# Two-layer modulated trunk with long convolution, short convolution and gated feed-forward blocks

A Trainium2 kernel in Tile, and a series of changes to it. Each change is traced through the code, then its result is given.

The kernel keeps 256 tokens on the free axis and 2048 features as 16 column blocks of 128 partitions, and runs a Python list of segments in order. Weights arrive by `nc.sync` DMA as `raw` chunks, are split by ScalarE and VectorE into `hi` and `lo` float32r parts, and feed three matmuls per product into PSUM; `next_chunk` emits chunks two ahead of the one in use. The modulation vectors are VectorE dot products taken from `mod_list`, paced by a `credit` that each emitted chunk adds to and by explicit calls that force progress. Activations, filter spectra and hidden blocks rotate through 31 four-KiB `slot` buffers, with smaller rings `t1`, `t2`, `raw`, `hi`, `lo` and `ps`. The framework derives all semaphores from reads and writes in code order, and a tile's buffer passes on after its last access.

## The inputs

The reference program's inputs, by name, type and shape:

~~~text
x: float32 [1, 256, 2048]
c: float32 [1, 2048]
ctx: float32 [1, 256, 2048]
c_ctx: float32 [2048]
norm1_g: float32 [2, 2048]
norm2_g: float32 [2, 2048]
w_mod: float32 [2, 2048, 12288]
b_mod: float32 [2, 12288]
ffn_w_gate: float32 [2, 2048, 5632]
ffn_w_up: float32 [2, 2048, 5632]
ffn_w_down: float32 [2, 5632, 2048]
hy_w_in: float32 [1, 2048, 6144]
hy_b_in: float32 [1, 6144]
hy_short_w: float32 [1, 3, 6144]
hy_short_b: float32 [1, 6144]
hy_f_w1: float32 [1, 33, 64]
hy_f_b1: float32 [1, 64]
hy_f_w2: float32 [1, 64, 64]
hy_f_b2: float32 [1, 64]
hy_f_w3: float32 [1, 64, 64]
hy_f_b3: float32 [1, 64]
hy_f_w4: float32 [1, 64, 4096]
hy_f_freq: float32 [1, 64]
hy_skip: float32 [1, 2048]
hy_w_out: float32 [1, 2048, 2048]
hy_b_out: float32 [1, 2048]
sc_w_in: float32 [1, 2048, 6144]
sc_conv_w: float32 [1, 3, 2048]
sc_w_out: float32 [1, 2048, 2048]
at_w_qkv: float32 [0, 2048, 3072]
at_q_g: float32 [0, 128]
at_k_g: float32 [0, 128]
at_w_o: float32 [0, 2048, 2048]
final_g: float32 [2048]
~~~

## The kernel

This version passes the check below.

~~~python
import math
from contextlib import ExitStack
import numpy as np
import concourse.bass as bass
import concourse.tile as tile
from concourse import mybir
from concourse.masks import make_identity
from concourse._compat import with_exitstack
F32 = mybir.dt.float32
F32R = mybir.dt.float32r
I32 = mybir.dt.int32
AF = mybir.ActivationFunctionType
ALU = mybir.AluOpType
P = 128
D = 2048
KT = D // P
T = 256
FF = 5632
NFA, NFB = 24, 20
G = 4
EPS = 1e-6
L_EMB = 33
L_ORD = 64
KB1 = 8
RSQRT_MAGIC = float(0x5F3759DF)
ROUND_MAGIC = 12582912.0
PI2_1 = 6.28125
PI2_2 = 0.0019350051879882812
PI2_3 = 2.0 * math.pi - PI2_1 - PI2_2
_VEC = [
    ("n1g", 2 * KT), ("n2g", 2 * KT), ("bmod", 2 * 6 * KT), ("hbin", 3 * KT),
    ("hsw", 9 * KT), ("hsb", 3 * KT), ("hbo", KT), ("scw", 3 * KT), ("fg", KT),
]
NV = sum(n for _, n in _VEC)
VOFF = {}
_o = 0
for _n, _c in _VEC:
    VOFF[_n] = _o
    _o += _c
class Seg:
    def __init__(self, fn, chunks=(), mods=0.0):
        self.fn, self.chunks, self.mods = fn, list(chunks), mods
@with_exitstack
def trunk_kernel(ctx: ExitStack, tc: tile.TileContext, A, out):
    nc = tc.nc
    cst = ctx.enter_context(tc.tile_pool(name="cst", bufs=1))
    rawp = ctx.enter_context(tc.tile_pool(name="rawp", bufs=5))
    hilo = ctx.enter_context(tc.tile_pool(name="hilo", bufs=3))
    slot = ctx.enter_context(tc.tile_pool(name="slot", bufs=31))
    tmp = ctx.enter_context(tc.tile_pool(name="tmp", bufs=6))
    psp = ctx.enter_context(tc.tile_pool(name="psp", bufs=8, space=bass.MemoryType.PSUM))
    uid = [0]
    def nm(s):
        uid[0] += 1
        return f"{s}_{uid[0]}"
    def S(shape, dt=F32, name="s"):
        return slot.tile(shape, dt, tag="slot", name=nm(name))
    def t1(name="t1", dt=F32):
        return tmp.tile([P, T], dt, tag="t1", name=nm(name))
    def t2(name="t2", dt=F32):
        return tmp.tile([P, 512], dt, tag="t2", name=nm(name), bufs=4)
    def ps(name="ps"):
        return psp.tile([P, 512], F32, tag="ps", name=nm(name))
    cb = cst.tile([P, D], F32, name="cb")
    nc.sync.dma_start(out=cb, in_=A["c"].partition_broadcast(P))
    vec = cst.tile([P, NV], F32, name="vec")
    nc.sync.dma_start(out=vec, in_=A["vecs"])
    def V(name, i=0, n=1):
        o = VOFF[name] + i
        return vec[:, o:o + n]
    zT = cst.tile([L_EMB, T], F32, name="zT")
    nc.sync.dma_start(out=zT, in_=A["k_zT"])
    fw1 = cst.tile([L_EMB, L_ORD], F32, name="fw1")
    nc.sync.dma_start(out=fw1, in_=A["hy_f_w1"][0])
    fw2 = cst.tile([L_ORD, L_ORD], F32, name="fw2")
    nc.sync.dma_start(out=fw2, in_=A["hy_f_w2"][0])
    fw3 = cst.tile([L_ORD, L_ORD], F32, name="fw3")
    nc.sync.dma_start(out=fw3, in_=A["hy_f_w3"][0])
    fcol = cst.tile([L_ORD, 4], F32, name="fcol")
    nc.sync.dma_start(out=fcol, in_=A["f_cols"])
    nc.scalar.activation(out=cb, in_=cb, func=AF.Silu)
    ones = cst.tile([P, P], F32, name="ones")
    nc.gpsimd.memset(ones, 1.0)
    ident = cst.tile([P, P], F32, name="ident")
    make_identity(nc, ident)
    mask0 = cst.tile([P, 1], F32, name="mask0")
    nc.gpsimd.memset(mask0, 1.0)
    nc.gpsimd.memset(mask0[0:1, :], 0.0)
    NU = 4
    upad = []
    for i in range(NU):
        u = cst.tile([P, T + 2], F32, name=f"upad{i}")
        nc.gpsimd.memset(u, 0.0)
        upad.append(u)
    ucount = [0]
    def next_upad():
        ucount[0] += 1
        return upad[ucount[0] % NU]
    macc, mval, msc = {}, {}, {}
    for l in range(2):
        for m in range(6):
            macc[l, m] = cst.tile([P, KT, 2], F32, name=f"macc{l}_{m}")
            mval[l, m] = cst.tile([P, KT], F32, name=f"mval{l}_{m}")
            if m in (1, 4):
                msc[l, m] = cst.tile([P, KT], F32, name=f"msc{l}_{m}")
    def mod_finish(l, m, k0, k1):
        v = mval[l, m][:, k0:k1]
        nc.vector.tensor_tensor(out=v, in0=macc[l, m][:, k0:k1, 0], in1=macc[l, m][:, k0:k1, 1], op=ALU.add)
        nc.vector.tensor_tensor(out=v, in0=v, in1=V("bmod", (l * 6 + m) * KT + k0, k1 - k0), op=ALU.add)
        if m in (1, 4):
            g = V("n1g" if m == 1 else "n2g", l * KT + k0, k1 - k0)
            nc.vector.scalar_tensor_tensor(out=msc[l, m][:, k0:k1], in0=v, scalar=1.0, in1=g, op0=ALU.add, op1=ALU.mult)
    mod_list = []
    for kb in range(4):
        for m in (1, 0):
            for kt in range(4 * kb, 4 * kb + 4):
                for h in range(2):
                    fin = (kt == 4 * kb + 3 and h == 1)
                    mod_list.append((0, m, kt, h, (4 * kb, 4 * kb + 4) if fin else None))
    for l, m in ((0, 2), (0, 4), (0, 3), (0, 5), (1, 1), (1, 0), (1, 2), (1, 4), (1, 3), (1, 5)):
        for kt in range(KT):
            for h in range(2):
                mod_list.append((l, m, kt, h, (0, KT) if (kt == KT - 1 and h == 1) else None))
    mod_pos = [0]
    def emit_mods(n):
        for _ in range(n):
            if mod_pos[0] >= len(mod_list):
                return
            l, m, kt, h, fin = mod_list[mod_pos[0]]
            mod_pos[0] += 1
            r = rawp.tile([P, 1024], F32, tag="raw", name=nm("mraw"))
            nc.sync.dma_start(out=r, in_=A["wm"][l, m, kt, h])
            nc.vector.scalar_tensor_tensor(
                out=r, in0=r, scalar=1.0, in1=cb[:, h * 1024:(h + 1) * 1024],
                op0=ALU.mult, op1=ALU.mult, accum_out=macc[l, m][:, kt, h:h + 1])
            if fin:
                mod_finish(l, m, *fin)
    def mods_through(n):
        emit_mods(max(0, n - mod_pos[0]))
    def need_mods(*lm):
        mods_through(1 + max(i for i, e in enumerate(mod_list) if e[:2] == lm))
    def split(dst_hi, dst_lo, src):
        nc.scalar.copy(out=dst_hi, in_=src)
        nc.vector.tensor_tensor(out=dst_lo, in0=src, in1=dst_hi.bitcast(F32), op=ALU.subtract)
    stream, spos, semit, ready = [], [0], [0], {}
    LA = 2
    credit = [0.0]
    def emit_chunk(i):
        ap, mods = stream[i]
        r = rawp.tile([P, 1024], F32, tag="raw", name=nm("wraw"))
        nc.sync.dma_start(out=r, in_=ap)
        hi = hilo.tile([P, 1024], F32R, tag="hi", name=nm("whi"))
        lo = hilo.tile([P, 1024], F32R, tag="lo", name=nm("wlo"))
        split(hi, lo, r)
        ready[i] = (hi, lo)
        credit[0] += mods
        n = int(credit[0])
        credit[0] -= n
        emit_mods(n)
    def next_chunk():
        i = spos[0]
        spos[0] += 1
        while semit[0] < min(i + LA + 1, len(stream)):
            emit_chunk(semit[0])
            semit[0] += 1
        return ready.pop(i)
    def lin(pss, rhs, k0, k1, start, stop):
        for kc in range(k0, k1, 2):
            hi, lo = next_chunk()
            for kk in range(2):
                xh, xl = rhs(kc + kk)
                for n in range(G):
                    o = pss[n][:, 0:T]
                    c0 = kk * 512 + n * P
                    wh, wl = hi[:, c0:c0 + P], lo[:, c0:c0 + P]
                    st = start and kc == k0 and kk == 0
                    sp = stop and kc + 2 >= k1 and kk == 1
                    nc.tensor.matmul(o, wh, xh, start=st, stop=False)
                    nc.tensor.matmul(o, wh, xl, start=False, stop=False)
                    nc.tensor.matmul(o, wl, xh, start=False, stop=sp)
    def rstd_from(psum_sum):
        v = cst.tile([P, T], F32, tag="rs_v", name=nm("rs_v"))
        nc.vector.tensor_scalar(out=v, in0=psum_sum, scalar1=1.0 / D, scalar2=EPS, op0=ALU.mult, op1=ALU.add)
        y = cst.tile([P, T], F32, tag="rs_y", name=nm("rs_y"))
        q = t1("rsq")
        nc.vector.tensor_scalar(out=q.bitcast(I32), in0=v.bitcast(I32), scalar1=1, scalar2=None, op0=ALU.logical_shift_right)
        nc.vector.tensor_scalar(out=y.bitcast(I32), in0=q.bitcast(I32), scalar1=-1.0, scalar2=RSQRT_MAGIC, op0=ALU.mult, op1=ALU.add)
        for _ in range(3):
            a = t1("rsa")
            nc.vector.tensor_tensor(out=a, in0=y, in1=y, op=ALU.mult)
            b = t1("rsb")
            nc.vector.scalar_tensor_tensor(out=b, in0=a, scalar=-0.5, in1=v, op0=ALU.mult, op1=ALU.mult)
            nc.vector.scalar_tensor_tensor(out=y, in0=b, scalar=1.5, in1=y, op0=ALU.add, op1=ALU.mult)
        return y
    class Acc:
        def __init__(self):
            self.t = None
        def add(self, x):
            sq = t1("sq")
            nc.scalar.activation(out=sq, in_=x, func=AF.Square)
            if self.t is None:
                self.t = cst.tile([P, T], F32, tag="ssacc", name=nm("ssacc"))
                nc.vector.tensor_copy(out=self.t, in_=sq)
            else:
                nc.vector.tensor_tensor(out=self.t, in0=self.t, in1=sq, op=ALU.add)
        def rstd(self):
            p = ps("pss")
            nc.tensor.matmul(p[:, 0:T], ones, self.t, start=True, stop=True)
            return rstd_from(p[:, 0:T])
    def act_tiles():
        hs = [S([P, 4, T], F32R, "ah") for _ in range(4)]
        ls = [S([P, 4, T], F32R, "al") for _ in range(4)]
        return hs, ls
    def getter(hs, ls):
        return lambda k: (hs[k // 4][:, k % 4, :], ls[k // 4][:, k % 4, :])
    def make_a(acts, kb, xt, u, rstd, l, first):
        sc, sh = (1, 0) if first else (4, 3)
        nc.vector.tensor_tensor(out=u, in0=xt, in1=rstd.unsqueeze(1).to_broadcast([P, 4, T]), op=ALU.mult)
        for j in range(4):
            kt = 4 * kb + j
            nc.scalar.activation(out=u[:, j, :], in_=u[:, j, :], func=AF.Identity,
                                 scale=msc[l, sc][:, kt:kt + 1], bias=mval[l, sh][:, kt:kt + 1])
        split(acts[0][kb], acts[1][kb], u)
    x0 = []
    for kb in range(4):
        xt = S([P, 4, T], F32, "xin")
        nc.sync.dma_start(out=xt, in_=A["xT"][:, 4 * kb:4 * kb + 4, :])
        x0.append(xt)
    def sin_layer(pre, bcol):
        y = tmp.tile([L_ORD, T], F32, tag="t1", name=nm("fy"))
        nc.vector.tensor_scalar(out=y, in0=pre, scalar1=fcol[:, bcol:bcol + 1], scalar2=fcol[:, 3:4], op0=ALU.add, op1=ALU.mult)
        k = tmp.tile([L_ORD, T], F32, tag="t1", name=nm("fk"))
        nc.vector.tensor_scalar(out=k, in0=y, scalar1=1.0 / (2 * math.pi), scalar2=ROUND_MAGIC, op0=ALU.mult, op1=ALU.add)
        nc.vector.tensor_scalar(out=k, in0=k, scalar1=-ROUND_MAGIC, scalar2=None, op0=ALU.add)
        for c in (PI2_1, PI2_2, PI2_3):
            nc.vector.scalar_tensor_tensor(out=y, in0=k, scalar=-c, in1=y, op0=ALU.mult, op1=ALU.add)
        nc.vector.tensor_scalar(out=y, in0=y, scalar1=3.1415925, scalar2=-3.1415925, op0=ALU.min, op1=ALU.max)
        h = cst.tile([L_ORD, T], F32, tag="fh", name=nm("fh"), bufs=1)
        nc.scalar.activation(out=h, in_=y, func=AF.Sin)
        return h
    p = ps("pf")
    nc.tensor.matmul(p[:L_ORD, :T], fw1, zT, start=True, stop=True)
    hd = sin_layer(p[:L_ORD, :T], 0)
    for w, bc in ((fw2, 1), (fw3, 2)):
        p = ps("pf")
        nc.tensor.matmul(p[:L_ORD, :T], w, hd, start=True, stop=True)
        hd = sin_layer(p[:L_ORD, :T], bc)
    pss0 = ps("pss0")
    for kb in range(4):
        sq = S([P, 4, T], F32, "sq0")
        nc.scalar.activation(out=sq, in_=x0[kb], func=AF.Square)
        for j in range(4):
            nc.tensor.matmul(pss0[:, 0:T], ones, sq[:, j, :], start=(kb == 0 and j == 0), stop=(kb == 3 and j == 3))
    rstd0 = rstd_from(pss0[:, 0:T])
    def load_dft(ap, pool_hi, pool_lo):
        r = rawp.tile([P, 1024], F32, tag="raw", name=nm("draw"))
        nc.sync.dma_start(out=r, in_=ap)
        split(pool_hi, pool_lo, r)
    kd = S([P, 1024], F32, "kd")
    nc.sync.dma_start(out=kd, in_=A["k_kd"])
    m_hi, m_lo = S([P, 1024], F32R, "mh"), S([P, 1024], F32R, "ml")
    Kb = []
    def filter_block(b):
        w4 = S([L_ORD, 2, 512], F32, "w4")
        nc.sync.dma_start(out=w4, in_=A["w4"][b])
        dec = S([P, 2, 512], F32, "dec")
        nc.sync.dma_start(out=dec, in_=A["k_decay"][b])
        sk = tmp.tile([1, 512], F32, tag="t2", name=nm("skip"), bufs=4)
        nc.sync.dma_start(out=sk, in_=A["hy_skip"][0:1, b * 512:(b + 1) * 512])
        hl = {}
        for t in range(2):
            pf, pb = ps("pkf"), ps("pkb")
            nc.tensor.matmul(pf, hd[:, t * P:(t + 1) * P], w4[:, 0, :], start=True, stop=True)
            nc.tensor.matmul(pb, hd[:, t * P:(t + 1) * P], w4[:, 1, :], start=True, stop=True)
            kf, kb = t2("kf"), t2("kb")
            nc.vector.tensor_tensor(out=kf, in0=pf, in1=dec[:, t, :], op=ALU.mult)
            if t == 0:
                nc.vector.scalar_tensor_tensor(out=kb, in0=pb, scalar=mask0, in1=dec[:, t, :], op0=ALU.mult, op1=ALU.mult)
            else:
                nc.vector.tensor_tensor(out=kb, in0=pb, in1=dec[:, t, :], op=ALU.mult)
            for which, op in ((0, ALU.add), (1, ALU.subtract)):
                if t == 0:
                    hl[which] = S([P, 2, 512], F32, "kfil")
                c = hl[which][:, t, :]
                nc.gpsimd.tensor_tensor(out=c, in0=kf, in1=kb, op=op)
                if which == 0 and t == 0:
                    nc.gpsimd.tensor_tensor(out=c[0:1, :], in0=c[0:1, :], in1=sk, op=ALU.add)
        res = []
        for which in range(2):
            kt = S([P, 2, 512], F32, "Kspec")
            for j in range(2):
                pk = ps("pk")
                for t in range(2):
                    c0 = which * 512 + t * 256 + j * P
                    nc.tensor.matmul(pk, kd[:, c0:c0 + P], hl[which][:, t, :], start=(t == 0), stop=(t == 1))
                nc.scalar.activation(out=kt[:, j, :], in_=pk, func=AF.Copy, scale=1.0 / T)
            res.append(kt)
        Kb.append(res)
    acts0 = act_tiles()
    for b in range(4):
        filter_block(b)
        mods_through(8 * (b + 1))
    load_dft(A["k_m"], m_hi, m_lo)
    mods_through(32)
    for kb in range(KB1 // 4):
        make_a(acts0, kb, x0[kb], x0[kb], rstd0, 0, True)
    segs = []
    X = {}
    def four_ps():
        return [ps() for _ in range(G)]
    a0 = getter(*acts0)
    part = {}
    def win_chunks(g, c0, c1):
        return [A["hw_in"][g, c] for c in range(c0, c1)]
    def stage1(g):
        def run():
            pss = four_ps()
            lin(pss, a0, 0, KB1, True, True)
            pt = S([P, 4, T], F32, "part")
            for n in range(G):
                nc.scalar.activation(out=pt[:, n, :], in_=pss[n][:, 0:T], func=AF.Identity, bias=V("hbin", g * 4 + n))
            part[g] = pt
        return run
    s1_groups = []
    for b in range(4):
        s1_groups += [4 + b, 8 + b]
    for g in s1_groups:
        segs.append(Seg(stage1(g), win_chunks(g, 0, KB1 // 2), mods=1.0))
    def finish_acts():
        mods_through(64)
        for kb in range(KB1 // 4, 4):
            make_a(acts0, kb, x0[kb], x0[kb], rstd0, 0, True)
    segs.insert(len(segs) - 1, Seg(finish_acts))
    def conv(u, out_ap, w, b_ap):
        c = t1("cv")
        if b_ap is None:
            nc.scalar.activation(out=c, in_=u[:, 1:T + 1], func=AF.Copy, scale=w(1))
        else:
            nc.scalar.activation(out=c, in_=u[:, 1:T + 1], func=AF.Identity, scale=w(1), bias=b_ap)
        c2 = t1("cv2")
        nc.vector.scalar_tensor_tensor(out=c2, in0=u[:, 0:T], scalar=w(0), in1=c, op0=ALU.mult, op1=ALU.add)
        nc.vector.scalar_tensor_tensor(out=out_ap, in0=u[:, 2:T + 2], scalar=w(2), in1=c2, op0=ALU.mult, op1=ALU.add)
    def hconv(u, out_ap, tix):
        conv(u, out_ap, lambda j: V("hsw", j * 48 + tix), V("hsb", tix))
    x1c, x0c, vx, vT, Y, Z0 = {}, {}, {}, {}, {}, {}
    def stage2_part(g, dst):
        def run():
            pss = four_ps()
            lin(pss, a0, KB1, KT, True, True)
            pt = part.pop(g)
            o = S([P, 4, T], F32, "x1c") if dst is x1c else S([P, 4, T], F32, "vx")
            for n in range(G):
                u = next_upad()
                nc.vector.tensor_tensor(out=u[:, 1:T + 1], in0=pss[n][:, 0:T], in1=pt[:, n, :], op=ALU.add)
                hconv(u, o[:, n, :], g * 4 + n)
                if dst is vx:
                    nc.vector.tensor_tensor(out=o[:, n, :], in0=o[:, n, :], in1=x1c[g - 8][:, n, :], op=ALU.mult)
            dst[g % 4] = o
        return run
    def stage2_x0(g):
        def run():
            pss = four_ps()
            lin(pss, a0, 0, KT, True, True)
            o = S([P, 4, T], F32, "x0c")
            for n in range(G):
                u = next_upad()
                nc.scalar.activation(out=u[:, 1:T + 1], in_=pss[n][:, 0:T], func=AF.Identity, bias=V("hbin", g * 4 + n))
                hconv(u, o[:, n, :], g * 4 + n)
            x0c[g] = o
        return run
    def seg_T(b):
        def run():
            h, l = S([P, 2, 512], F32R, "vTh"), S([P, 2, 512], F32R, "vTl")
            for t in range(2):
                pt = ps("pT")
                for n in range(G):
                    nc.tensor.transpose(out=pt[:, n * P:(n + 1) * P], in_=vx[b][:, n, t * P:(t + 1) * P], identity=ident)
                split(h[:, t, :], l[:, t, :], pt)
            vT[b] = (h, l)
        return run
    def seg_D(b):
        def run():
            h, l = vT.pop(b)
            U = []
            for f in range(4):
                pu = ps("pU")
                which, j = f // 2, f % 2
                for t in range(2):
                    c0 = which * 512 + t * 256 + j * P
                    wh, wl = m_hi[:, c0:c0 + P], m_lo[:, c0:c0 + P]
                    nc.tensor.matmul(pu, wh, h[:, t, :], start=(t == 0), stop=False)
                    nc.tensor.matmul(pu, wh, l[:, t, :], start=False, stop=False)
                    nc.tensor.matmul(pu, wl, h[:, t, :], start=False, stop=(t == 1))
                U.append(pu)
            Kc, Ks = Kb[b]
            yh = [S([P, 2, 512], F32R, "Yh") for _ in range(2)]
            yl = [S([P, 2, 512], F32R, "Yl") for _ in range(2)]
            for j in range(2):
                for which in range(2):
                    a, c = t2("ym"), t2("yn")
                    k1, k2 = (Kc, Ks) if which == 0 else (Ks, Kc)
                    nc.vector.tensor_tensor(out=a, in0=U[j], in1=k1[:, j, :], op=ALU.mult)
                    nc.vector.tensor_tensor(out=c, in0=U[2 + j], in1=k2[:, j, :], op=ALU.mult)
                    nc.gpsimd.tensor_tensor(out=a, in0=a, in1=c, op=ALU.subtract if which == 0 else ALU.add)
                    split(yh[which][:, j, :], yl[which][:, j, :], a)
            Y[b] = (yh, yl)
        return run
    def seg_I(b):
        def run():
            yh, yl = Y.pop(b)
            z = S([P, 4, T], F32, "z")
            for n in range(G):
                pz = ps("pz")
                o = pz[:, 0:T]
                i = 0
                for which in range(2):
                    for j in range(2):
                        c0 = which * 512 + j * 256
                        mh, ml = m_hi[:, c0:c0 + 256], m_lo[:, c0:c0 + 256]
                        wh = yh[which][:, j, n * P:(n + 1) * P]
                        wl = yl[which][:, j, n * P:(n + 1) * P]
                        nc.tensor.matmul(o, wh, mh, start=(i == 0), stop=False)
                        nc.tensor.matmul(o, wh, ml, start=False, stop=False)
                        nc.tensor.matmul(o, wl, mh, start=False, stop=(i == 3))
                        i += 1
                nc.vector.tensor_tensor(out=z[:, n, :], in0=o, in1=x0c[b][:, n, :], op=ALU.mult)
            zh, zl = S([P, 4, T], F32R, "zh"), S([P, 4, T], F32R, "zl")
            split(zh, zl, z)
            Z0[b] = (zh, zl)
        return run
    HM = 1.0
    for b in range(4):
        def sx1(b=b):
            return Seg(stage2_part(4 + b, x1c), win_chunks(4 + b, KB1 // 2, KT // 2), mods=HM)
        def sv(b=b):
            return Seg(stage2_part(8 + b, vx), win_chunks(8 + b, KB1 // 2, KT // 2), mods=HM)
        def sx0(b=b):
            return Seg(stage2_x0(b), win_chunks(b, 0, KT // 2), mods=HM)
        segs.append(sx1())
        if b > 0:
            segs.append(Seg(seg_D(b - 1)))
        segs.append(sv())
        if b > 0:
            segs.append(Seg(seg_I(b - 1)))
        segs.append(sx0())
        segs.append(Seg(seg_T(b)))
    xres = []
    def load_xres():
        need_mods(0, 2)
        for kb in range(4):
            xt = S([P, 4, T], F32, "xres")
            nc.sync.dma_start(out=xt, in_=A["xT"][:, 4 * kb:4 * kb + 4, :])
            xres.append(xt)
        for kt in range(KT):
            gb = cst.tile([P, 1], F32, tag="gb", name=nm("gb"), bufs=4)
            nc.vector.tensor_tensor(out=gb, in0=mval[0, 2][:, kt:kt + 1], in1=V("hbo", kt), op=ALU.mult)
            xa = xres[kt // 4][:, kt % 4, :]
            nc.scalar.activation(out=xa, in_=xa, func=AF.Identity, bias=gb)
    segs.append(Seg(load_xres))
    def z0(k):
        zh, zl = Z0[k // 4]
        return zh[:, k % 4, :], zl[:, k % 4, :]
    acc_box = {}
    def resid(pss, ng, l, gate, key):
        for n in range(G):
            kt = ng * 4 + n
            xa = xres[kt // 4][:, kt % 4, :]
            nc.vector.scalar_tensor_tensor(out=xa, in0=pss[n][:, 0:T], scalar=mval[l, gate][:, kt:kt + 1], in1=xa,
                                           op0=ALU.mult, op1=ALU.add)
            if key is not None:
                acc_box.setdefault(key, Acc()).add(xa)
    def wout_seg(name, ng, ks, rhs, l, gate, key, nk, box, mods):
        k0, k1 = ks
        def run():
            if k0 == 0:
                box[ng] = four_ps()
            lin(box[ng], rhs, k0, k1, k0 == 0, k1 == nk)
            if k1 == nk:
                need_mods(l, gate)
                resid(box.pop(ng), ng, l, gate, key)
        return Seg(run, [A[name][ng, c] for c in range(k0 // 2, k1 // 2)], mods)
    box0 = {}
    def w0(ng, ks):
        return wout_seg("hw_out", ng, ks, z0, 0, 2, "n2_0", KT, box0, HM)
    segs.append(w0(0, (0, 8)))
    segs.append(Seg(seg_D(3)))
    segs.append(w0(0, (8, 12)))
    segs.append(Seg(seg_I(3)))
    segs.append(w0(0, (12, 16)))
    for ng in range(1, 4):
        segs.append(w0(ng, (0, 16)))
    def norm_seg(l, first, key, store):
        def run():
            need_mods(l, 1 if first else 4)
            need_mods(l, 0 if first else 3)
            r = acc_box[key].rstd()
            acts = act_tiles()
            for kb in range(4):
                make_a(acts, kb, xres[kb], S([P, 4, T], F32, "an"), r, l, first)
            store["a"] = getter(*acts)
        return Seg(run)
    def ffn(l, key_in, key_out, mods):
        st = {}
        H = {}
        segs.append(norm_seg(l, False, key_in, st))
        def gu(g):
            def run():
                pss = four_ps()
                lin(pss, st["a"], 0, KT, True, True)
                if g % 2 == 0:
                    H[g // 2] = (S([P, 4, T], F32R, "hh"), S([P, 4, T], F32R, "hl"))
                hh, hl = H[g // 2]
                c = (g % 2) * 2
                ht = t2("ht")
                for j in range(2):
                    sg = t1("sg")
                    nc.scalar.activation(out=sg, in_=pss[j][:, 0:T], func=AF.Silu)
                    nc.vector.tensor_tensor(out=ht[:, j * T:(j + 1) * T], in0=pss[2 + j][:, 0:T], in1=sg, op=ALU.mult)
                split(hh[:, c:c + 2, :], hl[:, c:c + 2, :], ht.rearrange("p (a b) -> p a b", a=2))
            return Seg(run, [A["wgu"][l, g, c] for c in range(KT // 2)], mods)
        f0 = 0
        for ph, nf in enumerate((NFA, NFB)):
            for g in range(f0 // 2, (f0 + nf) // 2):
                segs.append(gu(g))
            def h(k, f0=f0):
                k += f0
                hh, hl = H[k // 4]
                return hh[:, k % 4, :], hl[:, k % 4, :]
            for ng in range(4):
                def run(ng=ng, h=h, nf=nf, ph=ph):
                    pss = four_ps()
                    lin(pss, h, 0, nf, True, True)
                    need_mods(l, 5)
                    resid(pss, ng, l, 5, key_out if ph == 1 else None)
                segs.append(Seg(run, [A["wd"][l, ng, c] for c in range(f0 // 2, (f0 + nf) // 2)], mods))
            f0 += nf
    ffn(0, "n2_0", "n1_1", 0.57)
    st1 = {}
    segs.append(norm_seg(1, True, "n1_1", st1))
    gcS, cvS, Z1 = {}, {}, {}
    def sc_seg(kind, b):
        def run():
            pss = four_ps()
            lin(pss, st1["a"], 0, KT, True, True)
            if kind == "gc":
                o = S([P, 4, T], F32, "gc")
                for n in range(G):
                    nc.scalar.copy(out=o[:, n, :], in_=pss[n][:, 0:T])
                gcS[b] = o
            elif kind == "xv":
                o = S([P, 4, T], F32, "cvS")
                for n in range(G):
                    u = next_upad()
                    nc.vector.tensor_tensor(out=u[:, 1:T + 1], in0=pss[n][:, 0:T], in1=gcS[b][:, n, :], op=ALU.mult)
                    conv(u, o[:, n, :], lambda j, n=n: V("scw", j * KT + b * 4 + n), None)
                cvS[b] = o
            else:
                zh, zl = S([P, 4, T], F32R, "zh"), S([P, 4, T], F32R, "zl")
                z = cvS[b]
                for n in range(G):
                    nc.vector.tensor_tensor(out=z[:, n, :], in0=pss[n][:, 0:T], in1=z[:, n, :], op=ALU.mult)
                split(zh, zl, z)
                Z1[b] = (zh, zl)
        g = {"gb": 0, "gc": 4, "xv": 8}[kind] + b
        return Seg(run, [A["sw_in"][g, c] for c in range(KT // 2)], 0.57)
    for b in range(4):
        for kind in ("gc", "xv", "gb"):
            segs.append(sc_seg(kind, b))
    def z1(k):
        zh, zl = Z1[k // 4]
        return zh[:, k % 4, :], zl[:, k % 4, :]
    box1 = {}
    for ng in range(4):
        segs.append(wout_seg("sw_out", ng, (0, 16), z1, 1, 2, "n2_1", KT, box1, 0.57))
    ffn(1, "n2_1", "fin", 0.57)
    def final():
        r = acc_box["fin"].rstd()
        for kb in range(4):
            o = S([P, 4, T], F32, "fo")
            for j in range(4):
                kt = kb * 4 + j
                nc.vector.scalar_tensor_tensor(out=o[:, j, :], in0=xres[kb][:, j, :], scalar=V("fg", kt), in1=r,
                                               op0=ALU.mult, op1=ALU.mult)
            nc.sync.dma_start(out=out[:, 4 * kb:4 * kb + 4, :], in_=o)
    segs.append(Seg(final))
    for s in segs:
        for ap in s.chunks:
            stream.append((ap, s.mods))
    for s in segs:
        s.fn()
    assert spos[0] == len(stream) and mod_pos[0] == len(mod_list), (spos, len(stream), mod_pos, len(mod_list))
def _chunks(w):
    k, n = w.shape
    return np.ascontiguousarray(
        w.reshape(k // 256, 2, P, n // 512, 512).transpose(3, 0, 2, 1, 4)).reshape(n // 512, k // 256, P, 1024)
def _cols(v):
    return np.ascontiguousarray(v.reshape(-1, P).T)
def _shape_constants():
    f32 = np.float32
    t = np.linspace(0.0, 1.0, T).astype(f32)[:, None]
    bands = (L_EMB - 1) // 2
    omega = (f32(2.0 * math.pi) * np.arange(T, dtype=f32)[:, None] / f32(T)).astype(f32)
    fb = np.linspace(1e-4, bands - 1, bands).astype(f32)[None, :]
    arg = (fb * omega).astype(np.float64)
    z = np.concatenate([t.astype(np.float64), np.cos(arg), -np.sin(arg)], axis=-1)
    max_decay = math.log(1e-2) / 0.3
    min_decay = math.log(1e-2) / 1.5
    deltas = np.linspace(min_decay, max_decay, D).astype(f32)
    decay = np.exp(-(t * np.abs(deltas)[None, :]).astype(np.float64)).astype(f32)
    lag = np.arange(T, dtype=np.float64)
    th = np.pi * (2 * np.arange(T, dtype=np.float64) + 1) / 512.0
    def pack(m):
        return m.reshape(2, P, T).transpose(1, 0, 2).reshape(P, 512)
    kd = np.concatenate([pack(np.cos(np.outer(lag, th))), pack(np.sin(np.outer(lag, th)))], axis=1)
    m = np.concatenate([pack(np.cos(np.outer(lag + 0.5, th))), pack(np.sin(np.outer(lag + 0.5, th)))], axis=1)
    return {
        "k_zT": np.ascontiguousarray(z.T.astype(f32)),
        "k_kd": np.ascontiguousarray(kd.astype(f32)),
        "k_m": np.ascontiguousarray(m.astype(f32)),
        "k_decay": np.ascontiguousarray(decay.reshape(2, P, 4, 512).transpose(2, 1, 0, 3)),
    }
def kernel(**inputs):
    import concourse.bacc as bacc
    from concourse.bass_utils import run_bass_kernel_spmd
    I = {k: np.asarray(v) for k, v in inputs.items()}
    arr = {
        "xT": np.ascontiguousarray(I["x"][0].T.reshape(KT, P, T).transpose(1, 0, 2)),
        "c": np.ascontiguousarray(I["c"].reshape(D)),
        "vecs": np.concatenate([
            _cols(I["norm1_g"]), _cols(I["norm2_g"]), _cols(I["b_mod"]), _cols(I["hy_b_in"]),
            _cols(I["hy_short_w"]), _cols(I["hy_short_b"]), _cols(I["hy_b_out"]),
            _cols(I["sc_conv_w"]), _cols(I["final_g"])], axis=1),
        "f_cols": np.ascontiguousarray(np.concatenate(
            [I["hy_f_b1"], I["hy_f_b2"], I["hy_f_b3"], I["hy_f_freq"]], axis=0).T),
        "wm": np.ascontiguousarray(
            I["w_mod"].reshape(2, 2, 1024, 6, KT, P).transpose(0, 3, 4, 1, 5, 2)),
        "hw_in": _chunks(I["hy_w_in"][0]),
        "hw_out": _chunks(I["hy_w_out"][0]),
        "sw_in": _chunks(I["sc_w_in"][0]),
        "sw_out": _chunks(I["sc_w_out"][0]),
        "wgu": np.stack([
            _chunks(np.stack([I["ffn_w_gate"][l].reshape(D, FF // 256, 256),
                              I["ffn_w_up"][l].reshape(D, FF // 256, 256)], axis=2).reshape(D, 2 * FF))
            for l in range(2)]),
        "wd": np.stack([_chunks(I["ffn_w_down"][l]) for l in range(2)]),
        "w4": np.ascontiguousarray(I["hy_f_w4"][0].reshape(L_ORD, 2, 4, 512).transpose(2, 0, 1, 3)),
    }
    for k in ("hy_f_w1", "hy_f_w2", "hy_f_w3", "hy_skip"):
        arr[k] = np.ascontiguousarray(I[k])
    arr.update(_shape_constants())
    nc = bacc.Bacc("TRN2", target_bir_lowering=False, num_devices=1)
    A = {k: nc.dram_tensor(f"in_{k}", v.shape, mybir.dt.from_np(v.dtype), kind="ExternalInput").ap()
         for k, v in arr.items()}
    out = nc.dram_tensor("out_0", (P, KT, T), F32, kind="ExternalOutput").ap()
    with tile.TileContext(nc) as tc:
        trunk_kernel(tc, A, out)
    r = run_bass_kernel_spmd(nc, [{f"in_{k}": v for k, v in arr.items()}], core_ids=[0])
    got = r.results[0]["out_0"]
    return np.ascontiguousarray(got.transpose(2, 1, 0).reshape(1, T, D))
~~~

## The check

Each version is built for the chip and then run in the instruction-level simulator with its race detector on. The run must end, and the outputs must be finite and agree with the reference within bounds. A version can fail by a data race (a PSUM bank conflict among them), a semaphore race, a deadlock, NaN or inf, wrong values, a read of memory that it has not written, or a refusal by the build. The simulator fills memory that was never written with NaN and refuses most reads of bytes that still belong to an earlier tile. Tile gives a tile its slot at its first write; tiles of one tag take their slots in the order in which the code first writes them, while other ready work may be reordered; a deadlock over slots is found when the kernel is built.

## Change 1, to the kernel above

~~~diff
--- before.py
+++ after.py
@@ -213,14 +213,14 @@
         return hs, ls
     def getter(hs, ls):
         return lambda k: (hs[k // 4][:, k % 4, :], ls[k // 4][:, k % 4, :])
-    def make_a(acts, kb, xt, u, rstd, l, first):
+    def make_a(acts, kt, xt, rstd, l, first):
         sc, sh = (1, 0) if first else (4, 3)
-        nc.vector.tensor_tensor(out=u, in0=xt, in1=rstd.unsqueeze(1).to_broadcast([P, 4, T]), op=ALU.mult)
-        for j in range(4):
-            kt = 4 * kb + j
-            nc.scalar.activation(out=u[:, j, :], in_=u[:, j, :], func=AF.Identity,
-                                 scale=msc[l, sc][:, kt:kt + 1], bias=mval[l, sh][:, kt:kt + 1])
-        split(acts[0][kb], acts[1][kb], u)
+        u = t1("an")
+        nc.vector.tensor_tensor(out=u, in0=xt, in1=rstd, op=ALU.mult)
+        a = t1("aa")
+        nc.vector.tensor_scalar(out=a, in0=u, scalar1=msc[l, sc][:, kt:kt + 1], scalar2=mval[l, sh][:, kt:kt + 1],
+                                op0=ALU.mult, op1=ALU.add)
+        split(acts[0][kt // 4][:, kt % 4, :], acts[1][kt // 4][:, kt % 4, :], a)
     x0 = []
     for kb in range(4):
         xt = S([P, 4, T], F32, "xin")
@@ -256,8 +256,8 @@
         r = rawp.tile([P, 1024], F32, tag="raw", name=nm("draw"))
         nc.sync.dma_start(out=r, in_=ap)
         split(pool_hi, pool_lo, r)
-    kd = S([P, 1024], F32, "kd")
-    nc.sync.dma_start(out=kd, in_=A["k_kd"])
+    kd_hi, kd_lo = S([P, 1024], F32R, "kdh"), S([P, 1024], F32R, "kdl")
+    load_dft(A["k_kd"], kd_hi, kd_lo)
     m_hi, m_lo = S([P, 1024], F32R, "mh"), S([P, 1024], F32R, "ml")
     Kb = []
     def filter_block(b):
@@ -279,12 +279,13 @@
             else:
                 nc.vector.tensor_tensor(out=kb, in0=pb, in1=dec[:, t, :], op=ALU.mult)
             for which, op in ((0, ALU.add), (1, ALU.subtract)):
-                if t == 0:
-                    hl[which] = S([P, 2, 512], F32, "kfil")
-                c = hl[which][:, t, :]
+                c = t2("kc")
                 nc.gpsimd.tensor_tensor(out=c, in0=kf, in1=kb, op=op)
                 if which == 0 and t == 0:
                     nc.gpsimd.tensor_tensor(out=c[0:1, :], in0=c[0:1, :], in1=sk, op=ALU.add)
+                if t == 0:
+                    hl[which] = (S([P, 2, 512], F32R, "kh"), S([P, 2, 512], F32R, "kl"))
+                split(hl[which][0][:, t, :], hl[which][1][:, t, :], c)
         res = []
         for which in range(2):
             kt = S([P, 2, 512], F32, "Kspec")
@@ -292,7 +293,11 @@
                 pk = ps("pk")
                 for t in range(2):
                     c0 = which * 512 + t * 256 + j * P
-                    nc.tensor.matmul(pk, kd[:, c0:c0 + P], hl[which][:, t, :], start=(t == 0), stop=(t == 1))
+                    wh, wl = kd_hi[:, c0:c0 + P], kd_lo[:, c0:c0 + P]
+                    xh, xl = hl[which][0][:, t, :], hl[which][1][:, t, :]
+                    nc.tensor.matmul(pk, wh, xh, start=(t == 0), stop=False)
+                    nc.tensor.matmul(pk, wh, xl, start=False, stop=False)
+                    nc.tensor.matmul(pk, wl, xh, start=False, stop=(t == 1))
                 nc.scalar.activation(out=kt[:, j, :], in_=pk, func=AF.Copy, scale=1.0 / T)
             res.append(kt)
         Kb.append(res)
@@ -302,8 +307,8 @@
         mods_through(8 * (b + 1))
     load_dft(A["k_m"], m_hi, m_lo)
     mods_through(32)
-    for kb in range(KB1 // 4):
-        make_a(acts0, kb, x0[kb], x0[kb], rstd0, 0, True)
+    for kt in range(KB1):
+        make_a(acts0, kt, x0[kt // 4][:, kt % 4, :], rstd0, 0, True)
     segs = []
     X = {}
     def four_ps():
@@ -328,8 +333,8 @@
         segs.append(Seg(stage1(g), win_chunks(g, 0, KB1 // 2), mods=1.0))
     def finish_acts():
         mods_through(64)
-        for kb in range(KB1 // 4, 4):
-            make_a(acts0, kb, x0[kb], x0[kb], rstd0, 0, True)
+        for kt in range(KB1, KT):
+            make_a(acts0, kt, x0[kt // 4][:, kt % 4, :], rstd0, 0, True)
     segs.insert(len(segs) - 1, Seg(finish_acts))
     def conv(u, out_ap, w, b_ap):
         c = t1("cv")
@@ -408,7 +413,7 @@
     def seg_I(b):
         def run():
             yh, yl = Y.pop(b)
-            z = S([P, 4, T], F32, "z")
+            zh, zl = S([P, 4, T], F32R, "zh"), S([P, 4, T], F32R, "zl")
             for n in range(G):
                 pz = ps("pz")
                 o = pz[:, 0:T]
@@ -423,9 +428,9 @@
                         nc.tensor.matmul(o, wh, ml, start=False, stop=False)
                         nc.tensor.matmul(o, wl, mh, start=False, stop=(i == 3))
                         i += 1
-                nc.vector.tensor_tensor(out=z[:, n, :], in0=o, in1=x0c[b][:, n, :], op=ALU.mult)
-            zh, zl = S([P, 4, T], F32R, "zh"), S([P, 4, T], F32R, "zl")
-            split(zh, zl, z)
+                z = t1("z")
+                nc.vector.tensor_tensor(out=z, in0=o, in1=x0c[b][:, n, :], op=ALU.mult)
+                split(zh[:, n, :], zl[:, n, :], z)
             Z0[b] = (zh, zl)
         return run
     HM = 1.0
@@ -495,8 +500,8 @@
             need_mods(l, 0 if first else 3)
             r = acc_box[key].rstd()
             acts = act_tiles()
-            for kb in range(4):
-                make_a(acts, kb, xres[kb], S([P, 4, T], F32, "an"), r, l, first)
+            for kt in range(KT):
+                make_a(acts, kt, xres[kt // 4][:, kt % 4, :], r, l, first)
             store["a"] = getter(*acts)
         return Seg(run)
     def ffn(l, key_in, key_out, mods):
@@ -556,10 +561,10 @@
                 cvS[b] = o
             else:
                 zh, zl = S([P, 4, T], F32R, "zh"), S([P, 4, T], F32R, "zl")
-                z = cvS[b]
                 for n in range(G):
-                    nc.vector.tensor_tensor(out=z[:, n, :], in0=pss[n][:, 0:T], in1=z[:, n, :], op=ALU.mult)
-                split(zh, zl, z)
+                    z = t1("z")
+                    nc.vector.tensor_tensor(out=z, in0=pss[n][:, 0:T], in1=cvS[b][:, n, :], op=ALU.mult)
+                    split(zh[:, n, :], zl[:, n, :], z)
                 Z1[b] = (zh, zl)
         g = {"gb": 0, "gc": 4, "xv": 8}[kind] + b
         return Seg(run, [A["sw_in"][g, c] for c in range(KT // 2)], 0.57)
~~~

`make_a`, `seg_I` and the `gb` branch of `sc_seg` now work per column block on `t1` tiles, and the filter spectra matmuls use split `kd_hi`/`kd_lo` and split taps. Two things are to be checked: whether the live `slot` tiles, taken in first-write order, never need more than 31 buffers, and whether the four `t2` buffers can serve `sk`, `kf`, `kb` and both `kc` tiles without a circular wait.

In code order, `seg_D(0)` begins with eight `Kspec` tiles, `m_hi` and `m_lo`, eight tiles of `acts0`, five `part`, `x0c[0]`, `x1c[1]` and the two of `vT[0]`: 27. The four `yh`/`yl` tiles are first written after the last matmul on `vT[0]`, so 25 + 4 = 29 are held, and 31 even with `vT[0]` counted. `filter_block(3)` holds 18, stage 1 ends at 26, `seg_T(0)` reaches 28 and `ffn` reaches 4 + 8 + 12 = 24. Code order is thus a schedule in which each first write finds a free `slot` buffer.

At `t == 0`, `sk`, `kf`, `kb` and the first `kc` hold the four `t2` buffers. The next first write is the second `kc`. Before it stand the add on `c[0:1, :]`, the last read of `sk`, and the `split`, the last read of the first `kc`; neither needs another `t2` buffer. The second `kc` is itself the last reader of `kf` and `kb`, so `t == 1` gets its buffers too. No wait points forward.

Verdict: it passes the check.

Result: the version passed the check.

## Change 2, on top of change 1

~~~diff
--- before.py
+++ after.py
@@ -137,8 +137,6 @@
                 mod_finish(l, m, *fin)
     def mods_through(n):
         emit_mods(max(0, n - mod_pos[0]))
-    def need_mods(*lm):
-        mods_through(1 + max(i for i, e in enumerate(mod_list) if e[:2] == lm))
     def split(dst_hi, dst_lo, src):
         nc.scalar.copy(out=dst_hi, in_=src)
         nc.vector.tensor_tensor(out=dst_lo, in0=src, in1=dst_hi.bitcast(F32), op=ALU.subtract)
@@ -332,7 +330,6 @@
     for g in s1_groups:
         segs.append(Seg(stage1(g), win_chunks(g, 0, KB1 // 2), mods=1.0))
     def finish_acts():
-        mods_through(64)
         for kt in range(KB1, KT):
             make_a(acts0, kt, x0[kt // 4][:, kt % 4, :], rstd0, 0, True)
     segs.insert(len(segs) - 1, Seg(finish_acts))
@@ -451,7 +448,6 @@
         segs.append(Seg(seg_T(b)))
     xres = []
     def load_xres():
-        need_mods(0, 2)
         for kb in range(4):
             xt = S([P, 4, T], F32, "xres")
             nc.sync.dma_start(out=xt, in_=A["xT"][:, 4 * kb:4 * kb + 4, :])
@@ -481,7 +477,6 @@
                 box[ng] = four_ps()
             lin(box[ng], rhs, k0, k1, k0 == 0, k1 == nk)
             if k1 == nk:
-                need_mods(l, gate)
                 resid(box.pop(ng), ng, l, gate, key)
         return Seg(run, [A[name][ng, c] for c in range(k0 // 2, k1 // 2)], mods)
     box0 = {}
@@ -496,8 +491,6 @@
         segs.append(w0(ng, (0, 16)))
     def norm_seg(l, first, key, store):
         def run():
-            need_mods(l, 1 if first else 4)
-            need_mods(l, 0 if first else 3)
             r = acc_box[key].rstd()
             acts = act_tiles()
             for kt in range(KT):
@@ -535,7 +528,6 @@
                 def run(ng=ng, h=h, nf=nf, ph=ph):
                     pss = four_ps()
                     lin(pss, h, 0, nf, True, True)
-                    need_mods(l, 5)
                     resid(pss, ng, l, 5, key_out if ph == 1 else None)
                 segs.append(Seg(run, [A["wd"][l, ng, c] for c in range(f0 // 2, (f0 + nf) // 2)], mods))
             f0 += nf
~~~

The change deletes `need_mods` with all its calls, and the `mods_through(64)` in `finish_acts`, leaving modulation work to the stream's credits. Two things are to be checked: whether the credits have issued all 64 first entries of `mod_list` before `finish_acts` reads `msc[0, 1]` and `mval[0, 0]`, and whether `mod_finish` for `msc[0, 4]` and `mval[0, 3]` is issued before the first `norm_seg` reads them.

Before the segments, `mods_through(32)` leaves `mod_pos` at 32. Seven `stage1` segments of four chunks run ahead of `finish_acts`, so the last index taken is 27, and `next_chunk` raises `semit` to 27 + `LA` + 1 = 30. Thirty chunks at `mods=1.0` issue 30 entries, which puts `mod_pos` at 62. Entries 48 to 55 finish columns 12 to 15 of `msc[0, 1]`. Entries 56 to 63 belong to `mval[0, 0]`, and only entry 63 carries `fin` for columns 12 to 15. Entries 62 and 63 go out with chunks 30 and 31, inside the last `stage1`, after `finish_acts` in code order. So at `kt` 12, `make_a` reads `mval[0, 0][:, kt:kt + 1]` as `scalar2` with no earlier write to order it behind. Those bytes are still unwritten at that point.

The other place holds. 128 chunks at 1.0 precede the first `norm_seg`, which gives 32 + 128 = 160 entries, and the last entry of `(0, 3)` is 159. The fault is the two missing entries.

Verdict: it reads memory that it has not written, or goes out of bounds.

Result: the version read memory that it had not written, or went out of bounds.

~~~text
RuntimeError: Attempt to read data for sbuf tensor mval0_0_107 (id: 21) accessed memory that's uninitialized
~~~

## Change 3, to the kernel above

~~~diff
--- before.py
+++ after.py
@@ -44,9 +44,9 @@
 def trunk_kernel(ctx: ExitStack, tc: tile.TileContext, A, out):
     nc = tc.nc
     cst = ctx.enter_context(tc.tile_pool(name="cst", bufs=1))
-    rawp = ctx.enter_context(tc.tile_pool(name="rawp", bufs=5))
+    rawp = ctx.enter_context(tc.tile_pool(name="rawp", bufs=6))
     hilo = ctx.enter_context(tc.tile_pool(name="hilo", bufs=3))
-    slot = ctx.enter_context(tc.tile_pool(name="slot", bufs=31))
+    slot = ctx.enter_context(tc.tile_pool(name="slot", bufs=32))
     tmp = ctx.enter_context(tc.tile_pool(name="tmp", bufs=6))
     psp = ctx.enter_context(tc.tile_pool(name="psp", bufs=8, space=bass.MemoryType.PSUM))
     uid = [0]
@@ -58,7 +58,7 @@
     def t1(name="t1", dt=F32):
         return tmp.tile([P, T], dt, tag="t1", name=nm(name))
     def t2(name="t2", dt=F32):
-        return tmp.tile([P, 512], dt, tag="t2", name=nm(name), bufs=4)
+        return tmp.tile([P, 512], dt, tag="t2", name=nm(name))
     def ps(name="ps"):
         return psp.tile([P, 512], F32, tag="ps", name=nm(name))
     cb = cst.tile([P, D], F32, name="cb")
~~~

The change gives `rawp` six buffers and `slot` 32, and lets the `t2` helper take the `tmp` pool's default of six. Two things are to be checked: whether all SBUF pools together still fit in the usable bytes of a partition, and whether tag `t2` may be asked for with the default count by `t2` and with `bufs=4` by `sk`.

Per partition, `cst` takes about 23.8 KiB, `rawp` 6 × 4 = 24, `hilo` 24, `slot` 32 × 4 = 128, and `tmp` would take six `t1` at 1 KiB plus six `t2` at 2 KiB, 18. The sum is 217.8 KiB against about 208 usable, so the pools do not fit. That total depends on which tags the code asks for, though, and when `filter_block(0)` starts, `rawp` and `hilo` have been asked for no tile at all, so it cannot be formed yet.

Tag `t2` is met earlier. The first request for it is `sk = tmp.tile([1, 512], F32, tag="t2", name=nm("skip"), bufs=4)` in `filter_block(0)`, which fixes the tag at four buffers. A few lines later `kf, kb = t2("kf"), t2("kb")` reaches `return tmp.tile([P, 512], dt, tag="t2", name=nm(name))`, which carries no count and takes the pool's `bufs=6`. Tiles of one tag share one set of buffers, so the tag cannot have four and six at once. The build stops at the `kf` request.

Verdict: the build refuses it.

Result: the version was refused by the build.

~~~text
AssertionError: In a pool, same tags must have the same bufs, align_bytes and offset, but bufs 6 != 4 or align_bytes 32 != 32 or offset None != None for t2
  line 656, in kernel: trunk_kernel(tc, A, out)
  line 301, in trunk_kernel: filter_block(b)
  line 275, in filter_block: kf, kb = t2("kf"), t2("kb")
  line 61, in t2: return tmp.tile([P, 512], dt, tag="t2", name=nm(name))
~~~

## Change 4, on top of change 1

~~~diff
--- before.py
+++ after.py
@@ -227,15 +227,15 @@
         nc.sync.dma_start(out=xt, in_=A["xT"][:, 4 * kb:4 * kb + 4, :])
         x0.append(xt)
     def sin_layer(pre, bcol):
-        y = tmp.tile([L_ORD, T], F32, tag="t1", name=nm("fy"))
+        y = cst.tile([L_ORD, T], F32, tag="fy", name=nm("fy"), bufs=2)
         nc.vector.tensor_scalar(out=y, in0=pre, scalar1=fcol[:, bcol:bcol + 1], scalar2=fcol[:, 3:4], op0=ALU.add, op1=ALU.mult)
-        k = tmp.tile([L_ORD, T], F32, tag="t1", name=nm("fk"))
+        k = cst.tile([L_ORD, T], F32, tag="fk", name=nm("fk"))
         nc.vector.tensor_scalar(out=k, in0=y, scalar1=1.0 / (2 * math.pi), scalar2=ROUND_MAGIC, op0=ALU.mult, op1=ALU.add)
         nc.vector.tensor_scalar(out=k, in0=k, scalar1=-ROUND_MAGIC, scalar2=None, op0=ALU.add)
         for c in (PI2_1, PI2_2, PI2_3):
             nc.vector.scalar_tensor_tensor(out=y, in0=k, scalar=-c, in1=y, op0=ALU.mult, op1=ALU.add)
         nc.vector.tensor_scalar(out=y, in0=y, scalar1=3.1415925, scalar2=-3.1415925, op0=ALU.min, op1=ALU.max)
-        h = cst.tile([L_ORD, T], F32, tag="fh", name=nm("fh"), bufs=1)
+        h = cst.tile([L_ORD, T], F32, tag="fh", name=nm("fh"), bufs=2)
         nc.scalar.activation(out=h, in_=y, func=AF.Sin)
         return h
     p = ps("pf")
~~~

In `sin_layer`, `y` and `k` move from tag `t1` to their own `cst` tags `fy` and `fk`, and `fh` gets two buffers. Two things are to be checked: whether the extra `cst` buffers fit in a partition beside the other pools, and whether the single `fk` buffer and the two-deep `fy` and `fh` keep each tile intact until its last read, including `hd` in `filter_block`.

`cst` without `sin_layer`'s tags holds `cb` 8192 bytes, `vec` 2304, `zT` 1024, three filter weights 768, `ones` and `ident` 1024, four `upad` at 1056, the `macc`, `mval` and `msc` tiles 2560, `rs_v`, `rs_y` and `ssacc` 3072, and 192 for `fcol`, `mask0` and four `gb`: 23360 bytes. A `[L_ORD, T]` tile spans 64 partitions but reserves its 1024 bytes on all 128. Two `fy`, one `fk` and two `fh` add 5120, which makes 28480 bytes, 27.8 KiB.

`rawp` takes 5 × 4 = 20 KiB, `hilo` 24 and `slot` 31 × 4 = 124, for 195.8 KiB in all. The Trainium skill's page "SBUF — State Buffer" leaves about 208 KiB per partition after the descriptor scratch, so 12.2 remain. `tmp` still needs six `t1` and four `t2`, 6 + 8 = 14 KiB, because every other user of `t1` stays. It cannot be placed.

The reuse itself is orderly: each layer's `k` is dead before the next layer's matmul, and no `fh` tile follows the `hd` that `filter_block` reads.

Verdict: the build refuses it.

Result: the version was refused by the build.

~~~text
ValueError: Not enough space for pool "tmp" with 14 kb per partition, max_allocated=0 in MemoryType.SB. There was 12.03125 kb per partition left
  Pool allocated at kernel.py:50
  line 661, in kernel: trunk_kernel(tc, A, out)
~~~

## Change 5, on top of change 1

~~~diff
--- before.py
+++ after.py
@@ -137,8 +137,6 @@
                 mod_finish(l, m, *fin)
     def mods_through(n):
         emit_mods(max(0, n - mod_pos[0]))
-    def need_mods(*lm):
-        mods_through(1 + max(i for i, e in enumerate(mod_list) if e[:2] == lm))
     def split(dst_hi, dst_lo, src):
         nc.scalar.copy(out=dst_hi, in_=src)
         nc.vector.tensor_tensor(out=dst_lo, in0=src, in1=dst_hi.bitcast(F32), op=ALU.subtract)
@@ -451,7 +449,6 @@
         segs.append(Seg(seg_T(b)))
     xres = []
     def load_xres():
-        need_mods(0, 2)
         for kb in range(4):
             xt = S([P, 4, T], F32, "xres")
             nc.sync.dma_start(out=xt, in_=A["xT"][:, 4 * kb:4 * kb + 4, :])
@@ -481,7 +478,6 @@
                 box[ng] = four_ps()
             lin(box[ng], rhs, k0, k1, k0 == 0, k1 == nk)
             if k1 == nk:
-                need_mods(l, gate)
                 resid(box.pop(ng), ng, l, gate, key)
         return Seg(run, [A[name][ng, c] for c in range(k0 // 2, k1 // 2)], mods)
     box0 = {}
@@ -496,8 +492,6 @@
         segs.append(w0(ng, (0, 16)))
     def norm_seg(l, first, key, store):
         def run():
-            need_mods(l, 1 if first else 4)
-            need_mods(l, 0 if first else 3)
             r = acc_box[key].rstd()
             acts = act_tiles()
             for kt in range(KT):
@@ -535,7 +529,6 @@
                 def run(ng=ng, h=h, nf=nf, ph=ph):
                     pss = four_ps()
                     lin(pss, h, 0, nf, True, True)
-                    need_mods(l, 5)
                     resid(pss, ng, l, 5, key_out if ph == 1 else None)
                 segs.append(Seg(run, [A["wd"][l, ng, c] for c in range(f0 // 2, (f0 + nf) // 2)], mods))
             f0 += nf
~~~

The change deletes `need_mods` and all its calls, keeping `mods_through(64)` in `finish_acts`, so later modulation work is paced by the stream's credits. Two things are to be checked: whether `mod_finish` for `msc[0, 4]` and `mval[0, 3]` is issued before the first `norm_seg` reads them, and whether every other read of `mval` or `msc`, in `load_xres`, `resid` and later `norm_seg` calls, follows its `mod_finish`.

`mods_through(64)` stands in `finish_acts`, where credits have brought `mod_pos` to 32 + 30 = 62, so it adds two entries. By the first `norm_seg`, 128 chunks at 1.0 have been consumed (32 in stage 1, 64 in stage 2, 32 of `hw_out`) and two more emitted at 0.57. That gives 34 + 128 + 1 = 163 entries. `(0, 4)` ends at entry 127 and `(0, 3)` at 159, so both `mod_finish` calls precede the reads.

`load_xres` follows 96 consumed and 98 emitted chunks: 132 entries, and `(0, 2)` ends at 95. The first `resid` with gate 5 comes after 110 emitted chunks at 0.57: 162 + 62 = 224, past 191. The `norm_seg` for `(1, 1)` and `(1, 0)` comes after 266 such chunks: 162 + 151 = 313, past 255 and also past 287, where `(1, 2)` ends. Before the last `norm_seg`, 394 such chunks give 224 credits, and 162 + 224 exceeds the list's 384 entries, so `(1, 4)`, `(1, 3)` and `(1, 5)` are all finished. Every read follows its write in code order, which the tracked dependencies keep.

Verdict: it passes the check.

Result: the version passed the check.

## Change 6, to the kernel above

~~~diff
--- before.py
+++ after.py
@@ -227,15 +227,15 @@
         nc.sync.dma_start(out=xt, in_=A["xT"][:, 4 * kb:4 * kb + 4, :])
         x0.append(xt)
     def sin_layer(pre, bcol):
-        y = tmp.tile([L_ORD, T], F32, tag="t1", name=nm("fy"))
+        y = cst.tile([L_ORD, T], F32, tag="fy", name=nm("fy"), bufs=2)
         nc.vector.tensor_scalar(out=y, in0=pre, scalar1=fcol[:, bcol:bcol + 1], scalar2=fcol[:, 3:4], op0=ALU.add, op1=ALU.mult)
-        k = tmp.tile([L_ORD, T], F32, tag="t1", name=nm("fk"))
+        k = cst.tile([L_ORD, T], F32, tag="fk", name=nm("fk"))
         nc.vector.tensor_scalar(out=k, in0=y, scalar1=1.0 / (2 * math.pi), scalar2=ROUND_MAGIC, op0=ALU.mult, op1=ALU.add)
         nc.vector.tensor_scalar(out=k, in0=k, scalar1=-ROUND_MAGIC, scalar2=None, op0=ALU.add)
         for c in (PI2_1, PI2_2, PI2_3):
             nc.vector.scalar_tensor_tensor(out=y, in0=k, scalar=-c, in1=y, op0=ALU.mult, op1=ALU.add)
         nc.vector.tensor_scalar(out=y, in0=y, scalar1=3.1415925, scalar2=-3.1415925, op0=ALU.min, op1=ALU.max)
-        h = cst.tile([L_ORD, T], F32, tag="fh", name=nm("fh"), bufs=1)
+        h = cst.tile([L_ORD, T], F32, tag="fh", name=nm("fh"), bufs=2)
         nc.scalar.activation(out=h, in_=y, func=AF.Sin)
         return h
     p = ps("pf")
~~~

In `sin_layer`, `y` and `k` leave the shared `t1` tag for `cst` tags `fy` and `fk`, and `fh` goes from one buffer to two. Two things are to be checked: whether the partition has room for the added `cst` buffers with every other pool unchanged, and whether the last `hd` keeps its `fh` buffer through all `filter_block` matmuls while the one `fk` buffer is reused per layer.

Each `fy`, `fk` or `fh` buffer is 256 float32 values, 1 KiB, reserved across all partitions although only `L_ORD` rows are used. The diff adds two `fy`, one `fk` and one further `fh` to `cst`: 4 KiB. `cst` held 24384 bytes before, with `cb` at 8192, four `upad` at 1056 and `vec` at 2304 the largest parts, so it becomes 28480 bytes, 27.8 KiB. Next to it stand `rawp` 20 KiB, `hilo` two tags of three 4 KiB tiles, 24, and `slot` 124.

Those four pools come to 195.8 KiB. The Trainium skill's "SBUF — State Buffer" page counts about 208 KiB usable in a partition, so 12.2 are left for `tmp`. That pool does not shrink: `t1` keeps six 1 KiB buffers for `rstd_from`, `conv` and `Acc`, and `t2` four of 2 KiB, 14 KiB together. The build has no room for it.

The lifetimes are not at fault. The third `hd` is the last `fh` tile written, and each layer's `k` is read out before the next layer's matmul can start.

Verdict: the build refuses it.

Result: the version was refused by the build.

~~~text
ValueError: Not enough space for pool "tmp" with 14 kb per partition, max_allocated=0 in MemoryType.SB. There was 12.03125 kb per partition left
  Pool allocated at kernel.py:50
  line 656, in kernel: trunk_kernel(tc, A, out)
~~~

## Change 7, on top of change 1

~~~diff
--- before.py
+++ after.py
@@ -44,9 +44,9 @@
 def trunk_kernel(ctx: ExitStack, tc: tile.TileContext, A, out):
     nc = tc.nc
     cst = ctx.enter_context(tc.tile_pool(name="cst", bufs=1))
-    rawp = ctx.enter_context(tc.tile_pool(name="rawp", bufs=5))
+    rawp = ctx.enter_context(tc.tile_pool(name="rawp", bufs=6))
     hilo = ctx.enter_context(tc.tile_pool(name="hilo", bufs=3))
-    slot = ctx.enter_context(tc.tile_pool(name="slot", bufs=31))
+    slot = ctx.enter_context(tc.tile_pool(name="slot", bufs=32))
     tmp = ctx.enter_context(tc.tile_pool(name="tmp", bufs=6))
     psp = ctx.enter_context(tc.tile_pool(name="psp", bufs=8, space=bass.MemoryType.PSUM))
     uid = [0]
~~~

The change raises `rawp` from five buffers to six and `slot` from 31 to 32, with no other edit. Two things are to be checked: whether the two added 4 KiB-per-partition buffers fit in usable SBUF beside `cst`, `hilo` and `tmp`, and whether the rotation of `raw` and `slot` tiles still hands each buffer on only after its former tile's last read.

`rawp` has one tag of `[P, 1024]` float32 tiles, 4 KiB each, so six buffers take 24 KiB; `slot`'s single tag has tiles of the same size, and 32 take 128 KiB. `hilo` holds three `hi` and three `lo`, 24 KiB. `cst` sums to 24384 bytes, 23.8 KiB: `cb` 8, `vec` 2.25, four `upad` about 4.1, five 1 KiB tiles (`zT`, `rs_v`, `rs_y`, `ssacc`, `fh`), and the small weights, constants and modulation columns. These four pools need 199.8 KiB.

The Trainium skill's "SBUF — State Buffer" page gives 224 KiB less a 16 KiB descriptor scratch, about 208 KiB. That leaves 8.2 KiB for `tmp`, the last SBUF pool opened, which asks for six `t1` at 1 KiB and four `t2` at 2 KiB: 14 KiB. The total of 213.8 KiB cannot be laid out, and the build refuses `tmp`.

Rotation plays no part. A buffer passes on only after every access to its former tile, and one more buffer per tag only shortens those waits.

Verdict: the build refuses it.

Result: the version was refused by the build.

~~~text
ValueError: Not enough space for pool "tmp" with 14 kb per partition, max_allocated=0 in MemoryType.SB. There was 8.03125 kb per partition left
  Pool allocated at kernel.py:50
  line 661, in kernel: trunk_kernel(tc, A, out)
~~~

## Change 8, on top of change 5

~~~diff
--- before.py
+++ after.py
@@ -44,9 +44,9 @@
 def trunk_kernel(ctx: ExitStack, tc: tile.TileContext, A, out):
     nc = tc.nc
     cst = ctx.enter_context(tc.tile_pool(name="cst", bufs=1))
-    rawp = ctx.enter_context(tc.tile_pool(name="rawp", bufs=5))
+    rawp = ctx.enter_context(tc.tile_pool(name="rawp", bufs=6))
     hilo = ctx.enter_context(tc.tile_pool(name="hilo", bufs=3))
-    slot = ctx.enter_context(tc.tile_pool(name="slot", bufs=31))
+    slot = ctx.enter_context(tc.tile_pool(name="slot", bufs=32))
     tmp = ctx.enter_context(tc.tile_pool(name="tmp", bufs=6))
     psp = ctx.enter_context(tc.tile_pool(name="psp", bufs=8, space=bass.MemoryType.PSUM))
     uid = [0]
@@ -58,7 +58,7 @@
     def t1(name="t1", dt=F32):
         return tmp.tile([P, T], dt, tag="t1", name=nm(name))
     def t2(name="t2", dt=F32):
-        return tmp.tile([P, 512], dt, tag="t2", name=nm(name), bufs=4)
+        return tmp.tile([P, 512], dt, tag="t2", name=nm(name))
     def ps(name="ps"):
         return psp.tile([P, 512], F32, tag="ps", name=nm(name))
     cb = cst.tile([P, D], F32, name="cb")
@@ -225,15 +225,15 @@
         nc.sync.dma_start(out=xt, in_=A["xT"][:, 4 * kb:4 * kb + 4, :])
         x0.append(xt)
     def sin_layer(pre, bcol):
-        y = tmp.tile([L_ORD, T], F32, tag="t1", name=nm("fy"))
+        y = cst.tile([L_ORD, T], F32, tag="fy", name=nm("fy"), bufs=2)
         nc.vector.tensor_scalar(out=y, in0=pre, scalar1=fcol[:, bcol:bcol + 1], scalar2=fcol[:, 3:4], op0=ALU.add, op1=ALU.mult)
-        k = tmp.tile([L_ORD, T], F32, tag="t1", name=nm("fk"))
+        k = cst.tile([L_ORD, T], F32, tag="fk", name=nm("fk"))
         nc.vector.tensor_scalar(out=k, in0=y, scalar1=1.0 / (2 * math.pi), scalar2=ROUND_MAGIC, op0=ALU.mult, op1=ALU.add)
         nc.vector.tensor_scalar(out=k, in0=k, scalar1=-ROUND_MAGIC, scalar2=None, op0=ALU.add)
         for c in (PI2_1, PI2_2, PI2_3):
             nc.vector.scalar_tensor_tensor(out=y, in0=k, scalar=-c, in1=y, op0=ALU.mult, op1=ALU.add)
         nc.vector.tensor_scalar(out=y, in0=y, scalar1=3.1415925, scalar2=-3.1415925, op0=ALU.min, op1=ALU.max)
-        h = cst.tile([L_ORD, T], F32, tag="fh", name=nm("fh"), bufs=1)
+        h = cst.tile([L_ORD, T], F32, tag="fh", name=nm("fh"), bufs=2)
         nc.scalar.activation(out=h, in_=y, func=AF.Sin)
         return h
     p = ps("pf")
~~~

The change enlarges `rawp`, `slot` and the `t2` helper's ring, moves `sin_layer`'s `y` and `k` to `cst` tags, and doubles `fh`. Two things are to be checked: whether the sum of all added buffers fits in a partition's usable SBUF, and whether tag `t2` accepts the pool default of six from `t2` together with `bufs=4` from `sk`.

The added buffers come to one `raw` and one `slot` at 4 KiB each, two `t2` at 2 KiB, and two `fy`, one `fk` and one `fh` at 1 KiB: 16 KiB. The version it starts from already lays out 205.8 KiB, with `cst` 23.8, `rawp` 20, `hilo` 24, `slot` 124 and `tmp` 14. The new sum of 221.8 KiB exceeds the 208 or so that a partition offers, so capacity is a fault. It needs every pool's tags, however, and `hi` and `lo` are first requested in `emit_chunk`, which runs only with the segments, long after the filter blocks.

Inside `filter_block(0)` the first request under `t2` is `sk`, with `bufs=4` written out. The next one is `kf, kb = t2("kf"), t2("kb")`, whose helper now reads `return tmp.tile([P, 512], dt, tag="t2", name=nm(name))` and so inherits `bufs=6` from the pool. One tag is one ring of buffers, and it cannot be given two lengths. The request for `kf` contradicts the one for `sk` while the code is still being traced, so it is met before the space is counted.

Verdict: the build refuses it.

Result: the version was refused by the build.

~~~text
AssertionError: In a pool, same tags must have the same bufs, align_bytes and offset, but bufs 6 != 4 or align_bytes 32 != 32 or offset None != None for t2
  line 654, in kernel: trunk_kernel(tc, A, out)
  line 304, in trunk_kernel: filter_block(b)
  line 273, in filter_block: kf, kb = t2("kf"), t2("kb")
  line 61, in t2: return tmp.tile([P, 512], dt, tag="t2", name=nm(name))
~~~

## Change 9, to the kernel above

~~~diff
--- before.py
+++ after.py
@@ -22,6 +22,8 @@
 L_EMB = 33
 L_ORD = 64
 KB1 = 8
+KD = 12
+XW = T + 2
 RSQRT_MAGIC = float(0x5F3759DF)
 ROUND_MAGIC = 12582912.0
 PI2_1 = 6.28125
@@ -117,10 +119,12 @@
                 for h in range(2):
                     fin = (kt == 4 * kb + 3 and h == 1)
                     mod_list.append((0, m, kt, h, (4 * kb, 4 * kb + 4) if fin else None))
-    for l, m in ((0, 2), (0, 4), (0, 3), (0, 5), (1, 1), (1, 0), (1, 2), (1, 4), (1, 3), (1, 5)):
-        for kt in range(KT):
-            for h in range(2):
-                mod_list.append((l, m, kt, h, (0, KT) if (kt == KT - 1 and h == 1) else None))
+    for l, ms in ((0, (2,)), (0, (4, 3)), (0, (5,)), (1, (1, 0)), (1, (2,)), (1, (4, 3)), (1, (5,))):
+        for kb in range(4):
+            for m in ms:
+                for kt in range(4 * kb, 4 * kb + 4):
+                    for h in range(2):
+                        mod_list.append((l, m, kt, h, (4 * kb, 4 * kb + 4) if (kt == 4 * kb + 3 and h == 1) else None))
     mod_pos = [0]
     def emit_mods(n):
         for _ in range(n):
~~~

The change reorders `mod_list` after its first 64 entries into blocks of four columns, interleaves scale with shift, finishes each block separately, and adds unused constants `KD` and `XW`. Two things are to be checked: whether `need_mods` still reaches the last block of each `mval` and `msc` before it is read, and whether every `macc` column is accumulated exactly once before the `mod_finish` that covers it.

`need_mods` takes the largest index whose `e[:2]` equals `(l, m)` and runs `mods_through` one past it. In the new list `(0, 2)` ends at 95, `(0, 4)` at 151, `(0, 3)` at 159, `(0, 5)` at 191, `(1, 1)` at 247, `(1, 0)` at 255, `(1, 2)` at 287, `(1, 4)` at 343, `(1, 3)` at 351 and `(1, 5)` at 383. Each is the `kb` 3 block's entry with `kt` 15 and `h` 1, which carries `fin`. `load_xres`, `norm_seg`, `wout_seg` and the `wd` segments call `need_mods` before they read, and entries 0 to 63 are unmoved under `mods_through(32)` and `mods_through(64)`.

For one `(l, m)` the loops give four `kb`, four `kt` and two `h`: 32 distinct entries, each writing one element per partition of `macc[l, m][:, kt, h:h + 1]`. `fin` sits on the eighth entry of a block and covers `4 * kb` to `4 * kb + 4`, exactly the columns those eight wrote. The four ranges tile 0 to 16, and the `bmod` and gain slices shift by the same `k0`. The list keeps 384 entries, and nothing reads `KD` or `XW`.

Verdict: it passes the check.

Result: the version passed the check.
